# A change to a kernel

A Trainium2 kernel in raw Bass for eight cores. Each change is traced through the code before it is run; then its result is given, and at the end why.

## The inputs

From the reference program:

~~~python
D_MODEL = 1024
BATCH = 16
SEQ = 2048
DEPTH = 1
SB_HEADS = 8
SB_HEAD_DIM = 64
MLA_HEADS = 8
MLA_NOPE_DIM = 64
MLA_ROPE_DIM = 32
MLA_V_DIM = 64
Q_LORA_RANK = 384
KV_LORA_RANK = 256
D_FF = 2816
CONV_WIDTH = 3
BLOCK_Q = 128
ROPE_BASE = 10000.0
EPS = 1e-6
SB_WIDTH = SB_HEADS * SB_HEAD_DIM
MLA_WIDTH = MLA_HEADS * MLA_V_DIM
MIX_WIDTH = SB_WIDTH + MLA_WIDTH
IN_COLS = 3 * SB_WIDTH + Q_LORA_RANK + KV_LORA_RANK + MLA_ROPE_DIM
MLA_QK_DIM = MLA_NOPE_DIM + MLA_ROPE_DIM
def setup_inputs(seed: int = 0) -> dict:
    key = jax.random.key(seed)
    ks = jax.random.split(key, 20)
    f32 = jnp.float32
    def nrm(k, shape, fan_in):
        return jax.random.normal(k, shape, f32) * (fan_in ** -0.5)
    def gain(k, shape):
        return 1.0 + 0.02 * jax.random.normal(k, shape, f32)
    x = jax.random.normal(ks[0], (BATCH, SEQ, D_MODEL), f32)
    offset = jax.random.randint(ks[1], (BATCH, 1), 0, 1024, dtype=jnp.int32)
    positions = (jnp.arange(SEQ, dtype=jnp.int32)[None, :] + offset).astype(jnp.int32)
    return {
        "x": x,
        "positions": positions,
        "g_mix": gain(ks[2], (DEPTH, D_MODEL)),
        "w_in": nrm(ks[3], (DEPTH, D_MODEL, IN_COLS), D_MODEL),
        "g_cq": gain(ks[4], (DEPTH, Q_LORA_RANK)),
        "w_uq": nrm(ks[5], (DEPTH, Q_LORA_RANK, MLA_HEADS * MLA_QK_DIM), Q_LORA_RANK),
        "g_ckv": gain(ks[6], (DEPTH, KV_LORA_RANK)),
        "w_ukv": nrm(ks[7], (DEPTH, KV_LORA_RANK, MLA_HEADS * (MLA_NOPE_DIM + MLA_V_DIM)), KV_LORA_RANK),
        "g_sb_out": gain(ks[8], (DEPTH, SB_WIDTH)),
        "g_mla_out": gain(ks[9], (DEPTH, MLA_WIDTH)),
        "w_out": nrm(ks[10], (DEPTH, MIX_WIDTH, D_MODEL), MIX_WIDTH),
        "g_ffn": gain(ks[11], (DEPTH, D_MODEL)),
        "w_up": nrm(ks[12], (DEPTH, D_MODEL, 2 * D_FF), D_MODEL),
        "conv_w": nrm(ks[13], (DEPTH, CONV_WIDTH, 2 * D_FF), CONV_WIDTH),
        "conv_b": 0.01 * jax.random.normal(ks[14], (DEPTH, 2 * D_FF), f32),
        "w_down": nrm(ks[15], (DEPTH, D_FF, D_MODEL), D_FF),
        "g_final": gain(ks[16], (D_MODEL,)),
    }
~~~

## The kernel

This version passes the check below. Parts that the changes do not touch are left out, as marked.

~~~python
import contextlib
import math
import numpy as np
import ml_dtypes
import concourse.bass as bass
import concourse.mybir as mybir
from concourse.bass_utils import run_bass_kernel_spmd
F32 = mybir.dt.float32
BF16 = mybir.dt.bfloat16
I32 = mybir.dt.int32
U8 = mybir.dt.uint8
AF = mybir.ActivationFunctionType
ALU = mybir.AluOpType
D = 1024
NCORES = 8
EPS = 1e-6
DFF = 2816
NJ = DFF // 128
SB_SCALE = 64 ** -0.5
MLA_SCALE = 96 ** -0.5
TWO_PI = 2.0 * math.pi
CW1 = 6.28125
CW2 = TWO_PI - CW1
PI_SAFE = 3.1415925
WSLOTS = 4
WCOLS = 11 * 256
class Arena:
    def __init__(self, ap, limit):
        self.ap, self.off, self.limit = ap, 0, limit
# ... lines 30 to 44 left out
    def __init__(self):
        self.taken = [0] * 8
        self.filled = [0] * 8
        self.at = {}
    def use(self, key, bank, takers=1):
        self.filled[bank] += 1
        before = self.taken[bank]
        self.taken[bank] += takers
        self.at[key] = (bank, before, self.filled[bank], self.taken[bank])
class Tally:
    def __init__(self):
        self.n, self.at = 0, {}
    def add(self, key):
        self.n += 1
        self.at[key] = self.n
def build_program(S, NSEQ):
    NB = S // 128
    NT = S // 512
    NU = NSEQ * NT
    assert S % 512 == 0
    nc = bass.Bass("TRN2", target_bir_lowering=False, dynamic_dma_scratch_size=2048)
    def din(name, shape, dt):
        return nc.dram_tensor(name, list(shape), dt, kind="ExternalInput").ap()
    def scratch(name, shape):
        return nc.dram_tensor(name, list(shape), BF16).ap()
# ... lines 70 to 81 left out
    gfin_d = din("g_final", [128, D], F32)
    cw_d = din("cw", [128, 2 * NJ * 4], F32)
    cb_d = din("cbf", [128, 5 * 128], BF16)
    invf_d = din("invf", [128, 16], F32)
    out_d = nc.dram_tensor("out", [NSEQ, S, D], F32, kind="ExternalOutput").ap()
    W16 = {name: scratch("b_" + name, [rows * 128, cols]) for name, rows, cols in (
        ("in", 9, 2048), ("uq", 1, 3 * 768), ("ukv", 1, 2 * 1024), ("out", 4, 2048), ("up", NJ, 2048), ("dn", 8, WCOLS))}
    W32 = {"in": win_d, "uq": wuq_d, "ukv": wukv_d, "out": wout_d, "up": wup_d, "dn": wdn_d}
    WC = {"in": 2048, "uq": 3 * 768, "ukv": 2 * 1024, "out": 2048, "up": 2048, "dn": WCOLS}
    ksb_d = scratch("k_sb", [NSEQ, 4, 128, S])
    vsb_d = scratch("v_sb", [NSEQ, 4, 128, NB * 128])
    kml_d = scratch("k_ml", [NSEQ, 8, 96, S])
    vml_d = scratch("v_ml", [NSEQ, 8, 128, NB * 65])
    def sb_pieces(T):
        return [(pair, hh, kb, max(0, (kb - 4 * T) * 128))
                for pair in range(4) for kb in range(4 * T + 3, -1, -1) for hh in range(2)]
    def ml_pieces(T):
        return [(h, kb, max(0, (kb - 4 * T) * 128)) for h in range(8) for kb in range(4 * T + 3, -1, -1)]
    SBP = [sb_pieces(T) for T in range(NT)]
    MLP = [ml_pieces(T) for T in range(NT)]
    def lags(t, n, k):
        return [t - lag if 0 <= t - lag < n else None for lag in range(k)]
    COST = {"tr": 480, "c": 2240, "ctr": 300, "qk": 1720, "v": 1760, "mA": 920, "mC": 480, "otr": 480,
            "op": 1760, "htr": 480, "ug": 1720, "uv": 1720, "dn": 2400}
    def y_p1(u):
        st = [("norm", u, 0), ("xload", u, 2), ("norm", u, 1), ("xload", u, 3), ("tr", u, 0), ("norm", u, 2),
              ("tr", u, 1), ("norm", u, 3), ("tr", u, 2)]
        if u == 0:
            st.append(("tab", 0, 0))
        return st + [("c", u, 0), ("tr", u, 3), ("c", u, 1), ("ctr", u, 0), ("c", u, 2), ("ctr", u, 1), ("c", u, 3),
                     ("ctr", u, 2)]
    def y_qkv(u):
        st = [("qk", u, 4), ("ctr", u, 3), ("qk", u, 5), ("krope", u, 0), ("qk", u, 6), ("qk", u, 7), ("kstore", u, 0)]
        st += [("qk", u, oc) for oc in range(4)]
        return st + [("v", u, i) for i in range(4)] + [("vstore", u, 0)]
    def y_pro_qkv(u, n):
        return [("on", u, 0), ("qk", n, 4), ("ctr", n, 3), ("on", u, 1), ("qk", n, 5), ("otr", u, 0), ("krope", n, 0),
                ("on", u, 2), ("qk", n, 6), ("otr", u, 1), ("qk", n, 7), ("kstore", n, 0), ("on", u, 3), ("otr", u, 2),
                ("op", u, 0), ("qk", n, 0), ("otr", u, 3), ("op", u, 1), ("qk", n, 1), ("op", u, 2), ("op", u, 3),
                ("op", u, 4), ("qk", n, 2), ("op", u, 5), ("hn", u, 0), ("qk", n, 3), ("op", u, 6), ("hn", u, 1),
                ("op", u, 7), ("htr", u, 0), ("hn", u, 2), ("htr", u, 1), ("hn", u, 3), ("v", n, 0),
                ("v", n, 1), ("htr", u, 2), ("v", n, 2), ("v", n, 3), ("vstore", n, 0), ("htr", u, 3)]
    def y_mp(u):
        st = []
        for t in range(8 + 2):
            if 0 <= t - 1 < 8:
                st.append(("mB", u, t - 1))
            if 0 <= t - 2 < 8:
                st.append(("mC", u, t - 2))
            if t < 8:
                st.append(("mA", u, t))
        return st + [("mstore", u, 0)]
    def y_pro(u):
        st = [("on", u, 0), ("on", u, 1), ("otr", u, 0), ("on", u, 2), ("otr", u, 1), ("on", u, 3), ("otr", u, 2),
              ("otr", u, 3)]
        st += [("op", u, i) for i in range(5)]
        st += [("hn", u, 0), ("op", u, 5), ("hn", u, 1), ("htr", u, 0), ("op", u, 6), ("hn", u, 2), ("htr", u, 1),
               ("op", u, 7), ("hn", u, 3), ("htr", u, 2), ("htr", u, 3)]
        return st
    def y_up(u):
        st = [("hc", u, 0)] if u % NT else []
        for j in range(NJ + 1):
            if j < NJ:
                st.append(("ug", u, j))
            if j:
                st.append(("cv", u, j - 1))
            if j < NJ:
                st += [("uv", u, j), ("cg", u, j)]
            if j:
                st.append(("gt", u, j - 1))
        return st
    def y_down(u):
        st = [("dn", u, i) for i in range(12)]
        st += [("dn", u, 12), ("dn", u, 13), ("en", u, 0), ("dn", u, 14), ("en", u, 1), ("dn", u, 15), ("en", u, 2),
               ("en", u, 3)]
        return st
    def woven(xs, ys):
        def placed(items, cost):
            total = sum(cost) or 1
            at, out = 0, []
            for it, c in zip(items, cost):
                out.append(((at + c / 2) / total, it))
                at += c
            return out
        px = placed(xs, [it[3] for it in xs])
        py = placed(ys, [COST.get(it[0], 1) for it in ys])
        return [it for _, it in sorted(px + py, key=lambda p: p[0])]
    def x_sb(u):
        p = SBP[u % NT]
        out = []
        for t in range(len(p) + 4):
            f = 512 - p[min(t, len(p) - 1)][3]
            out += [("sa", u, t, f), ("sb", u, t, 3 * f)]
        return out
    def x_ml(u):
        p = MLP[u % NT]
        out = []
        for t in range(len(p) + 2):
            f = 512 - p[min(t, len(p) - 1)][2]
            out += [("ma", u, t, f), ("mb", u, t, f)]
        return out
    ORDER = [("xload", 0, 0), ("xload", 0, 1)] + y_p1(0) + y_qkv(0)
    for u in range(NU):
        nx = u + 1 < NU
        ys = [("xload", u + 1, 0), ("xload", u + 1, 1)] if nx else []
        ys += y_mp(u)
        if u >= 2:
            ys += y_down(u - 2)
        ys += y_p1(u + 1) if nx else []
        ys += [("xl", u - 1, i) for i in range(4)] if u >= 1 else []
        if nx and u >= 1:
            ys += y_pro_qkv(u - 1, u + 1)
        elif nx:
            ys += y_qkv(u + 1)
        else:
            ys += y_pro(u - 1)
        ORDER += woven(x_sb(u), ys)
        ORDER += woven(x_ml(u), y_up(u - 1) if u >= 1 else [])
    ORDER += y_down(NU - 2) if NU >= 2 else []
    ORDER += [("xl", NU - 1, i) for i in range(4)] + y_pro(NU - 1) + y_up(NU - 1) + y_down(NU - 1)
    bk = Banks()
    xseq, sp_c, lks_c, lkz_c, kcp_c, xn_c, gt_c, lin_c, hal_c = (Tally() for _ in range(9))
    xn_slot, xn_before = {}, {}
    xn_ring = []
    TRN = {"norm": "tr", "on": "otr", "hn": "htr"}
    slab_no, slab_end, slab_src = {}, [], []
    sb_no, sb_list = {}, []
    a_no, a_list = {}, []
    kv_no, kv_end = {}, []
    ny = 0
    def ybank(key, takers=1):
        nonlocal ny
        bk.use(key, 5 + ny % 3, takers)
        ny += 1
    def slab(item, group, row, end):
        slab_no.setdefault(item, []).append(len(slab_end))
        slab_end.append(end)
        slab_src.append((group, row))
    for it in ORDER:
        kind, u, i = it[0], it[1], it[2]
        b, T = divmod(u, NT)
        if kind == "sa":
            ps = SBP[T]
            s0, _, _, s3 = lags(i, len(ps), 4)
            if s0 is not None:
                pair, hh, kb, ql = ps[s0]
                sb_no[(u, s0)] = len(sb_list)
                sb_list.append((u, s0))
                bk.use((u, "z", s0), s0 % 4)
                if hh == 0 and kb == 4 * T + 3:
                    lkz_c.add((u, pair, 0))
                    lkz_c.add((u, pair, 1))
                    kv_no[(u, "s", pair)] = len(kv_end)
                    kv_end.append((u, "o", pair))
            if s3 is not None and ps[s3][2] > 0:
                lks_c.add((u, s3))
        elif kind == "sb":
            ps = SBP[T]
            _, s1, s2, s3, s4 = lags(i, len(ps), 5)
            if s1 is not None:
                sp_c.add((u, s1))
            if s2 is not None:
                bk.use((u, "c", s2), s2 % 4)
            if s3 is not None:
                a_no[(u, "s", s3)] = len(a_list)
                a_list.append((u, "s", s3))
            if s4 is not None and ps[s4][1] == 0 and ps[s4][2] == 4 * T + 3:
                bk.use((u, "o", ps[s4][0]), 4)
        elif kind == "ma":
            ps = MLP[T]
            s0, s1 = lags(i, len(ps), 2)
            if s0 is not None:
                bk.use((u, "mz", s0), s0 % 3)
                if ps[s0][1] == 4 * T + 3:
                    kv_no[(u, "m", ps[s0][0])] = len(kv_end)
                    kv_end.append((u, "mo", ps[s0][0]))
            if s1 is not None:
                a_no[(u, "m", s1)] = len(a_list)
                a_list.append((u, "m", s1))
        elif kind == "mb":
            ps = MLP[T]
            s2 = lags(i, len(ps), 3)[2]
            if s2 is not None and ps[s2][1] == 4 * T + 3:
                bk.use((u, "mo", ps[s2][0]), 3 + ps[s2][0] % 2)
        elif kind in TRN:
            if kind == "norm":
                xseq.add((u, i))
            n = len(xn_ring)
            xn_slot[(kind, u, i)] = n % 3
            xn_before[(kind, u, i)] = xn_ring[n - 3] if n >= 3 else None
            xn_ring.append((u, TRN[kind], i))
            xn_c.add((kind, u, i))
        elif kind in ("tr", "ctr", "otr", "htr"):
            ybank((u, kind, i))
        elif kind == "c":
# ... lines 277 to 281 left out
            ybank((u, "cb", i), 2)
        elif kind == "qk":
            if i % 2 == 0:
                slab(it, "in", 3 + i // 2, (u, "qk", i + 1))
            ybank((u, "qk", i), 2 if i < 4 else 1)
        elif kind == "v":
            if i == 0:
# ... lines 289 to 297 left out
        elif kind == "mB":
            kcp_c.add((u, i))
        elif kind == "mC":
            ybank((u, "mtr", i))
        elif kind == "op":
# ... lines 303 to 306 left out
        elif kind in ("ug", "uv"):
# ... lines 308 to 310 left out
        elif kind in ("cg", "cv"):
# ... lines 312 to 314 left out
        elif kind == "gt":
            gt_c.add((u, i))
        elif kind == "dn":
            if i % 4 == 0:
                slab(it, "dn", i // 2, (u, "dn", i + 3))
                slab(it, "dn", i // 2 + 1, (u, "dn", i + 3))
            ybank((u, "dn", i))
    at = bk.at
    NW = len(slab_end)
# ... lines 324 to 329 left out
    with contextlib.ExitStack() as es:
        def sbt(name, shape, dt):
            return es.enter_context(nc.sbuf_tensor(name, list(shape), dt))
        def sem(name):
            return es.enter_context(nc.semaphore(name))
        ARENA_BYTES = 221 * 1024 + 512
# ... lines 336 to 365 left out
        LKS = [arena.take([128, 512], BF16) for _ in range(4)]
# ... lines 367 to 402 left out
        banks = [es.enter_context(nc.psum_tensor("pb%d" % i, [128, 512], F32)) for i in range(8)]
# ... lines 404 to 429 left out
        for u, what, p in a_list:
            T = u % NT
# ... lines 432 to 434 left out
            else:
                h, kb, ql = MLP[T][p]
                end = (u, "mo", h) if kb == 0 else None
            if end is None:
                n_av += 1
                a_end.append((d_av, n_av))
            else:
                a_end.append((full[at[end][0]], at[end][2]))
        def is_full(eng, key):
            i, _, n, _ = at[key]
            eng.wait_ge(full[i], n)
            return banks[i]
        def is_taken(eng, key):
            i, _, _, n = at[key]
            eng.wait_ge(free[i], n)
        def freed(key):
            return free[at[key][0]]
        def wait_sp(eng, u, p):
            eng.wait_ge(d_sp, sp_c.at[(u, p)])
        def wait_a(eng, u, what, p):
            is_taken(eng, (u, "c" if what == "s" else "mz", p))
        def wait_av(eng, k):
            if k >= 0:
                s, v = a_end[k]
                eng.wait_ge(s, v)
        def slots_free(done, nw):
            return nw < NW and (nw < WSLOTS or slab_end[nw - WSLOTS] in done)
        def slot_is_free(eng, nw):
            if nw >= WSLOTS:
                is_full(eng, slab_end[nw - WSLOTS])
                old = slab_src[nw - WSLOTS]
                if first[old] == nw - WSLOTS:
                    eng.wait_ge(st_w[nw % WSLOTS], 16 * sum(1 for n in first.values() if n % WSLOTS == nw % WSLOTS and n < nw))
        def slab_landed(eng, n):
            casts = sum(1 for m in first.values() if m % WSLOTS == n % WSLOTS and m <= n)
            if first[slab_src[n]] == n:
                eng.wait_ge(l_c[n % WSLOTS], 16 * casts)
            else:
                eng.wait_ge(l_w[n % WSLOTS], 16 * (n // WSLOTS + 1 - casts))
        def ends_of(it):
            kind, u, i = it[0], it[1], it[2]
            if kind == "c":
                return [(u, "ca", i), (u, "cb", i)]
            if kind == "mA":
                return [(u, "mq", i), (u, "mkv", i)]
            return [(u, kind, i)]
        def wait_conv(eng, u, j, half):
            b, T = divmod(u, NT)
            if T:
                eng.wait_ge((d_cg, d_cv)[half], (b * (NT - 1) + T - 1) * NJ + j + 1)
            else:
                is_taken(eng, (u, ("ug", "uv")[half], j))
        class Own:
            def __init__(self, eng, sem_):
                self.eng, self.sem, self.n = eng, sem_, 0
            def settle(self, ins):
                ins.then_inc(self.sem)
                self.n += 1
                self.eng.wait_ge(self.sem, self.n)
        def tensor_program(pe):
            pe.wait_ge(k_cbf, 16)
            def fill(key):
                i, n, _, _ = at[key]
                if n:
                    pe.wait_ge(free[i], n)
                return banks[i]
            def landed(it):
                for n in slab_no.get(it, []):
                    slab_landed(pe, n)
            def wv(n, rows, cols):
                return wsl[n % WSLOTS][:, 0:rows * cols].rearrange("p (a b) -> p a b", a=rows)
            for it in ORDER:
                kind, u, i = it[0], it[1], it[2]
                b, T = divmod(u, NT)
                landed(it)
                if kind == "sa":
                    ps = SBP[T]
                    s0 = lags(i, len(ps), 1)[0]
                    if s0 is not None:
                        pair, hh, kb, ql = ps[s0]
                        kn = kv_no[(u, "s", pair)]
                        p = fill((u, "z", s0))
                        if hh == 0 and kb == 4 * T + 3:
                            pe.wait_ge(l_k[kn % 2], 16 * (kn // 2 + 1))
                            if pair == 0:
                                for oc in range(4):
                                    is_taken(pe, (u, "qk", oc))
                        ins = pe.matmul(p[:, 0:512 - ql], lhsT=kslot[kn % 2][:, kb * 128:(kb + 1) * 128], rhs=Qz[u % 2][:, 2 * pair + hh, ql:512],
                                        start=True, stop=kb < 4 * T, skip_group_check=True)
# ... lines 524 to 526 left out
                elif kind == "sb":
                    ps = SBP[T]
                    _, _, s2, _, s4 = lags(i, len(ps), 5)
                    if s2 is not None:
                        pair, hh, kb, ql = ps[s2]
                        n = 512 - ql
# ... lines 533 to 540 left out
                        ins.then_inc(full[at[(u, "c", s2)][0]])
                    if s4 is not None:
                        pair, hh, kb, ql = ps[s4]
                        k = a_no[(u, "s", s4)]
# ... lines 545 to 550 left out
                        for q in range(ql // 128, 4):
                            last = kb == 0 and hh == 1 and q == 3
                            ins = pe.matmul(banks[4][:, q * 128 + hh * 64:q * 128 + hh * 64 + 64], lhsT=a_sb[k % 4][:, q * 128 - ql:q * 128 - ql + 128],
                                            rhs=vslot[kn % 2][:, kb * 128 + hh * 64:kb * 128 + hh * 64 + 64],
                                            start=opens and q == ql // 128, stop=last, skip_group_check=True)
                        ins.then_inc(full[4] if kb == 0 and hh == 1 else d_av)
                elif kind == "ma":
                    ps = MLP[T]
                    s0 = lags(i, len(ps), 1)[0]
                    if s0 is not None:
                        h, kb, ql = ps[s0]
                        kn = kv_no[(u, "m", h)]
# ... lines 563 to 573 left out
                elif kind == "mb":
                    ps = MLP[T]
                    s2 = lags(i, len(ps), 3)[2]
                    if s2 is not None:
                        h, kb, ql = ps[s2]
                        k = a_no[(u, "m", s2)]
# ... lines 580 to 586 left out
                        for q in range(ql // 128, 4):
                            last = kb == 0 and q == 3
                            ins = pe.matmul(banks[ob][:, q * 65:q * 65 + 65], lhsT=a_sb[k % 4][:, q * 128 - ql:q * 128 - ql + 128],
                                            rhs=vslot[kn % 2][:, kb * 65:kb * 65 + 65],
                                            start=opens and q == ql // 128, stop=last, skip_group_check=True)
                        ins.then_inc(full[ob] if kb == 0 else d_av)
                elif kind in ("tr", "otr", "htr"):
                    key = (u, kind, i)
                    src = {"tr": "norm", "otr": "on", "htr": "hn"}[kind]
                    ptr = fill(key)[:].bitcast(BF16)
                    pe.wait_ge(d_xn, xn_c.at[(src, u, i)])
# ... lines 598 to 601 left out
                elif kind == "c":
                    is_taken(pe, (u, "tr", i))
                    if i == 0:
                        c0, c1, c2 = slab_no[it]
# ... lines 606 to 614 left out
                    ins.then_inc(full[at[(u, "cb", i)][0]])
                elif kind == "ctr":
                    key = (u, "ctr", i)
                    ptr = fill(key)[:].bitcast(BF16)
                    is_taken(pe, (u, "ca", i))
# ... lines 620 to 622 left out
                    ins.then_inc(full[at[key][0]])
                elif kind == "qk":
                    key = (u, "qk", i)
                    if i % 2 == 0:
                        wqk = wv(slab_no[it][0], 8, 256)
# ... lines 628 to 640 left out
                elif kind == "mA":
                    blk, g = divmod(i, 2)
                    if i == 0:
                        wq, wkv = wv(slab_no[it][0], 3, 768), wv(slab_no[it][1], 2, 1024)
                        for j in range(4):
                            is_taken(pe, (u, "ctr", j))
                    pq, pkv = fill((u, "mq", i)), fill((u, "mkv", i))
                    for kc in range(3):
# ... lines 649 to 652 left out
                    ins.then_inc(full[at[(u, "mkv", i)][0]])
                elif kind == "mC":
                    key = (u, "mtr", i)
                    ptr = fill(key)[:].bitcast(BF16)
# ... lines 657 to 664 left out
                elif kind == "op":
# ... lines 666 to 668 left out
                    if half == 0:
                        is_taken(pe, (u, "otr", blk))
                    p = fill((u, "op", i))
                    for q in range(2):
                        for kc in range(8):
                            ins = pe.matmul(p[:, q * 256:(q + 1) * 256], lhsT=oT[:, kc, blk * 128:(blk + 1) * 128], rhs=wo[q][:, kc, :], start=(kc == 0), stop=(kc == 7))
                    ins.then_inc(full[at[(u, "op", i)][0]])
                elif kind in ("ug", "uv"):
                    if kind == "ug":
                        wu = wv(slab_no[it][0], 8, 256)
                        if i == 0:
                            for blk in range(4):
                                is_taken(pe, (u, "htr", blk))
                    part = 0 if kind == "ug" else 1
                    p = fill((u, kind, i))
                    for kc in range(8):
                        ins = pe.matmul(p[:], lhsT=wu[:, kc, part * 128:(part + 1) * 128], rhs=hF[:, kc, :], start=(kc == 0), stop=(kc == 7))
                    ins.then_inc(full[at[(u, kind, i)][0]])
                elif kind == "dn":
                    q, blk = divmod(i, 4)
                    if blk == 0:
                        wd = [wv(n, 11, 256) for n in slab_no[it]]
                    if i == 0:
                        pe.wait_ge(d_gt, gt_c.at[(u, NJ - 1)])
                    p = fill((u, "dn", i))
                    for j in range(NJ):
                        ins = pe.matmul(p[:, 0:256], lhsT=gT[:, j, blk * 128:(blk + 1) * 128], rhs=wd[j // 11][:, j % 11, :], start=(j == 0), stop=(j == NJ - 1))
                    ins.then_inc(full[at[(u, "dn", i)][0]])
        def scalar_program(act):
            own = Own(act, s_act)
            def evac(key, dst, src, scale=None):
                is_full(act, key)
                if scale is None:
                    ins = act.activation(out=dst, in_=src, func=AF.Copy)
                else:
                    ins = act.activation(out=dst, in_=src, func=AF.Copy, scale=scale)
                ins.then_inc(freed(key))
            def evac_tr(key, dst, parts):
                p = banks[at[key][0]][:].bitcast(BF16)[:, 0:parts * 128]
                evac(key, dst, p.rearrange("p (a b) -> p a b", a=parts))
            def rstd(dst, mid, src):
                own.settle(act.activation(out=mid, in_=src, func=AF.Ln, bias=EPS))
                return act.activation(out=dst, in_=mid, func=AF.Exp, scale=-0.5)
            act.wait_ge(k_cw, 16)
            for it in ORDER:
                kind, u, i = it[0], it[1], it[2]
                b, T = divmod(u, NT)
                if kind == "sa":
                    ps = SBP[T]
                    s1 = lags(i, len(ps), 2)[1]
                    if s1 is not None:
                        n = 512 - ps[s1][3]
                        g = sb_no[(u, s1)]
                        p = is_full(act, (u, "z", s1))
                        if g >= 2:
                            act.wait_ge(d_sp, g - 1)
                        act.activation(out=e_sb[g % 2][:, 0:n], in_=p[:, 0:n], func=AF.Exp).then_inc(freed((u, "z", s1)))
                elif kind == "sb":
                    ps = SBP[T]
                    _, s1, _, s3, _ = lags(i, len(ps), 5)
                    if s3 is not None:
                        n = 512 - ps[s3][3]
                        k = a_no[(u, "s", s3)]
                        p = is_full(act, (u, "c", s3))
                        wait_av(act, k - 4)
                        act.activation(out=a_sb[k % 4][:, 0:n], in_=p[:, 0:n], func=AF.Exp).then_inc(freed((u, "c", s3)))
                    if s1 is not None:
                        n = 512 - ps[s1][3]
                        g = sb_no[(u, s1)]
                        is_taken(act, (u, "z", s1))
                        if g >= 3:
                            u3, p3 = sb_list[g - 3]
                            is_full(act, (u3, "c", p3))
                            if (u3, p3) in lks_c.at:
                                act.wait_ge(d_lks, lks_c.at[(u3, p3)])
                        act.activation(out=sp_sb[g % 3][:, 0:n], in_=e_sb[g % 2][:, 0:n], func=AF.Ln, bias=1.0).then_inc(d_sp)
                elif kind == "ma":
                    ps = MLP[T]
                    s1 = lags(i, len(ps), 2)[1]
                    if s1 is not None:
                        n = 512 - ps[s1][2]
                        k = a_no[(u, "m", s1)]
                        p = is_full(act, (u, "mz", s1))
                        wait_av(act, k - 4)
                        act.activation(out=a_sb[k % 4][:, 0:n], in_=p[:, 0:n], func=AF.Exp, scale=MLA_SCALE).then_inc(freed((u, "mz", s1)))
                elif kind == "tab":
                    for bb in range(NSEQ):
                        for which, dst in ((0, sin_t[bb]), (1, cos_t[bb])):
                            act.wait_ge(d_trv, 2 * bb + which + 1)
                            act.activation(out=dst, in_=rt1, func=AF.Sin).then_inc(d_trig)
                elif kind == "norm":
                    n = xseq.at[(u, i)] - 1
                    c = (n % 8) * 4
# ... lines 762 to 765 left out
                    rstd(stat[:, c + 2:c + 3], stat[:, c + 1:c + 2], stat[:, c:c + 1]).then_inc(d_rms)
                elif kind == "tr" and i % 2 == 0:
                    evac_tr((u, "tr", i), hT[:, :, i * 128:(i + 1) * 128], 8)
                elif kind == "c":
                    scs = sc[i % 2]
# ... lines 771 to 780 left out
                    rstd(scs[:, 4:6], scs[:, 2:4], scs[:, 0:2]).then_inc(d_crms)
                elif kind == "ctr" and i % 2 == 0:
                    evac_tr((u, "ctr", i), cT[:, :, i * 128:(i + 1) * 128], 5)
                elif kind == "qk":
                    key = (u, "qk", i)
                    p = banks[at[key][0]]
                    if i < 4:
# ... lines 788 to 795 left out
                elif kind == "mB":
# ... lines 797 to 807 left out
                    act.activation(out=ktm[s][:, :, 0:64], in_=kvv[:, :, 0:64], func=AF.Copy).then_inc(d_mcopy)
                elif kind == "mC" and i % 2 == 0:
                    blk, g = divmod(i, 2)
                    key = (u, "mtr", i)
# ... lines 812 to 816 left out
                    act.activation(out=kmst[0:96, g * 4:g * 4 + 4, blk * 128:(blk + 1) * 128], in_=ptr[0:96, 512:1024].rearrange("p (a b) -> p a b", a=4), func=AF.Copy).then_inc(freed(key))
                elif kind == "on":
                    if i == 0:
                        if u >= 1:
# ... lines 821 to 828 left out
                    rstd(sos[:, 4:6], sos[:, 2:4], sos[:, 0:2]).then_inc(d_oms)
                elif kind == "otr" and i % 2 == 0:
                    evac_tr((u, "otr", i), oT[:, :, i * 128:(i + 1) * 128], 8)
                elif kind == "hn":
                    n = u * 4 + i
                    c = 32 + (n % 4) * 4
                    is_taken(act, (u, "op", 4 + i))
                    own.settle(act.activation(out=junk, in_=x1[:, i, :], func=AF.Square, scale=D ** -0.5, accum_out=stat[:, c:c + 1]))
                    rstd(stat[:, c + 2:c + 3], stat[:, c + 1:c + 2], stat[:, c:c + 1]).then_inc(d_hms)
                elif kind == "htr" and i % 2 == 0:
                    evac_tr((u, "htr", i), hF[:, :, i * 128:(i + 1) * 128], 8)
                elif kind in ("cg", "cv"):
                    half = 0 if kind == "cg" else 1
                    key = (u, "ug" if half == 0 else "uv", i)
                    cj = i * 2 + half
                    dst = (cg if half == 0 else cv)[i % 2]
                    p = is_full(act, key)
                    if u * NJ + i >= 2:
                        act.wait_ge(d_gt, u * NJ + i - 1)
                    act.activation(out=dst, in_=p[:], func=AF.Identity, scale=cw[:, cj, 2:3], bias=cw[:, cj, 3:4]).then_inc(d_lin)
                    if T < NT - 1:
                        if i == 0 and half == 0 and T:
                            act.wait_ge(d_hc, b * (NT - 1) + T)
                        act.activation(out=halo[:, cj, :], in_=p[:, 510:512], func=AF.Copy).then_inc(d_hal)
                elif kind == "gt":
                    wait_conv(act, u, i, 0)
                    if u * NJ + i >= 2:
                        act.wait_ge(d_sg, u * NJ + i - 1)
                    act.activation(out=th[i % 2], in_=cg[i % 2], func=AF.Tanh, scale=0.5).then_inc(d_th)
                elif kind == "en":
                    n = u * 4 + i
                    c = 64 + (n % 4) * 4
                    if i == 0:
                        act.wait_ge(d_sg, (u + 1) * NJ)
                    is_taken(act, (u, "dn", 12 + i))
                    own.settle(act.activation(out=junk, in_=x1[:, i, :], func=AF.Square, scale=D ** -0.5, accum_out=stat[:, c:c + 1]))
                    rstd(stat[:, c + 2:c + 3], stat[:, c + 1:c + 2], stat[:, c:c + 1]).then_inc(d_yms)
        def vector_program(dve):
            own = Own(dve, s_dve)
            def evac(key, dst, src, scale=None):
                is_full(dve, key)
                if scale is None:
                    ins = dve.tensor_copy(dst, src)
                else:
                    ins = dve.tensor_scalar(out=dst, in0=src, scalar1=scale, scalar2=None, op0=ALU.mult)
                ins.then_inc(freed(key))
            def evac_tr(key, dst, parts):
                p = banks[at[key][0]][:].bitcast(BF16)[:, 0:parts * 128]
                evac(key, dst, p.rearrange("p (a b) -> p a b", a=parts))
            def mul(out, a, b_, op=ALU.mult):
                return dve.tensor_tensor(out=out, in0=a, in1=b_, op=op)
            def xn_free(k):
                if xn_before[k] is not None:
                    is_full(dve, xn_before[k])
                return xn[xn_slot[k]]
            dve.wait_ge(k_gmix, 16)
            for it in ORDER:
                kind, u, i = it[0], it[1], it[2]
                b, T = divmod(u, NT)
                if kind == "sa":
                    ps = SBP[T]
                    s3 = lags(i, len(ps), 4)[3]
                    if s3 is not None:
                        pair, hh, kb, ql = ps[s3]
                        if kb > 0:
                            g = sb_no[(u, s3)]
                            lk = LKS[(pair % 2) * 2 + hh]
                            wait_sp(dve, u, s3)
                            is_full(dve, (u, "c", s3))
                            if kb == 4 * T + 3:
                                dve.wait_ge(d_lkz, lkz_c.at[(u, pair, hh)])
                            else:
                                dve.wait_ge(d_lks, lks_c.at[(u, s3 - 2)])
                            mul(lk[:, ql:512], lk[:, ql:512], sp_sb[g % 3][:, 0:512 - ql], ALU.add).then_inc(d_lks)
                elif kind == "sb":
                    ps = SBP[T]
                    s4 = lags(i, len(ps), 5)[4]
                    if s4 is not None and ps[s4][1] == 1 and ps[s4][2] == 0:
                        pair = ps[s4][0]
                        if u >= 2 and pair == 0:
                            dve.wait_ge(d_xn, xn_c.at[("on", u - 2, 3)])
                        evac((u, "o", pair), o_sb[u % 2][:, :, pair * 128:(pair + 1) * 128], banks[4][:].rearrange("p (a b) -> p a b", a=4))
                elif kind == "mb":
                    ps = MLP[T]
                    s2 = lags(i, len(ps), 3)[2]
                    if s2 is not None and ps[s2][1] == 0:
                        h = ps[s2][0]
                        key = (u, "mo", h)
                        ov = is_full(dve, key)[:, 0:260].rearrange("p (a b) -> p a b", a=4)
                        if u >= 1 and h == 0:
                            dve.wait_ge(d_xn, xn_c.at[("on", u - 1, 3)])
                        rs = rec[h % 4]
                        own.settle(dve.reciprocal(rs, ov[:, :, 64]))
                        mul(o_ml[:, :, h * 64:(h + 1) * 64], ov[:, :, 0:64], rs.unsqueeze(2).to_broadcast([128, 4, 64])).then_inc(freed(key))
                elif kind == "tab":
                    dve.wait_ge(k_invf, 16)
                    for bb in range(NSEQ):
                        dve.wait_ge(l_pos, 16 * (bb + 1))
                        own.settle(dve.tensor_copy(posf, posi))
                        own.settle(mul(ang, invf.unsqueeze(1).to_broadcast([128, NB, 16]), posf.unsqueeze(2).to_broadcast([128, NB, 16])))
                        for which, shift in ((0, 0.0), (1, 0.25)):
                            own.settle(dve.tensor_scalar(out=rt0, in0=ang, scalar1=1.0 / TWO_PI, scalar2=shift, op0=ALU.mult, op1=ALU.add))
                            own.settle(dve.tensor_copy(ki, rt0))
                            own.settle(dve.tensor_copy(rt0, ki))
# ... lines 933 to 936 left out
                            if which == 1:
                                own.settle(dve.tensor_scalar(out=rt1, in0=rt1, scalar1=math.pi / 2, scalar2=None, op0=ALU.add))
                            dve.tensor_scalar(out=rt1, in0=rt1, scalar1=PI_SAFE, scalar2=-PI_SAFE, op0=ALU.min, op1=ALU.max).then_inc(d_trv)
                elif kind == "norm":
                    n = xseq.at[(u, i)] - 1
                    c = (n % 8) * 4
                    dve.wait_ge(d_rms, n + 1)
                    dst = xn_free(it)
                    dve.scalar_tensor_tensor(out=dst, in0=xt[n % 2], scalar=stat[:, c + 2:c + 3], in1=gmix, op0=ALU.mult, op1=ALU.mult).then_inc(d_xn)
                elif kind == "tr" and i % 2 == 1:
                    evac_tr((u, "tr", i), hT[:, :, i * 128:(i + 1) * 128], 8)
                elif kind == "c":
                    n = u * 4 + i
# ... lines 950 to 953 left out
                    if i >= 2:
                        is_full(dve, (u, "ctr", i - 2))
                    for nm, lo, hi, s_ in (("ca", 0, 384, 4), ("cb", 384, 640, 5)):
                        key = (u, nm, i)
# ... lines 958 to 960 left out
                        ins.then_inc(freed(key))
                elif kind == "ctr" and i % 2 == 1:
                    evac_tr((u, "ctr", i), cT[:, :, i * 128:(i + 1) * 128], 5)
                elif kind == "krope":
                    if u == 0:
# ... lines 966 to 976 left out
                    mul(kro[:, :, 16:32], rq[2], rq[3], ALU.add).then_inc(d_kro)
                elif kind == "qk":
                    key = (u, "qk", i)
                    p = banks[at[key][0]]
                    if i < 4:
# ... lines 982 to 990 left out
                elif kind == "mB":
# ... lines 992 to 1012 left out
                    dve.tensor_copy(vmst4[:, g * 4:g * 4 + 4, blk, 0:64], kvv[:, :, 64:128]).then_inc(freed(key))
                elif kind == "mC" and i % 2 == 1:
                    blk, g = divmod(i, 2)
                    key = (u, "mtr", i)
# ... lines 1017 to 1021 left out
                    dve.tensor_copy(kmst[0:96, g * 4:g * 4 + 4, blk * 128:(blk + 1) * 128], ptr[0:96, 512:1024].rearrange("p (a b) -> p a b", a=4)).then_inc(freed(key))
                elif kind == "on":
                    if u == 0 and i == 0:
                        dve.wait_ge(k_gob, 16)
# ... lines 1026 to 1031 left out
                    ins.then_inc(d_xn)
                elif kind == "otr" and i % 2 == 1:
                    evac_tr((u, "otr", i), oT[:, :, i * 128:(i + 1) * 128], 8)
                elif kind == "op":
                    half, blk = divmod(i, 4)
# ... lines 1037 to 1041 left out
                    mul(xs, p[:], xs, ALU.add).then_inc(freed(key))
                elif kind == "hn":
                    n = u * 4 + i
                    if n == 0:
# ... lines 1046 to 1049 left out
                    dve.scalar_tensor_tensor(out=dst, in0=x1[:, i, :], scalar=stat[:, c + 2:c + 3], in1=gffn, op0=ALU.mult, op1=ALU.mult).then_inc(d_xn)
                elif kind == "htr" and i % 2 == 1:
                    evac_tr((u, "htr", i), hF[:, :, i * 128:(i + 1) * 128], 8)
                elif kind == "hc":
                    dve.wait_ge(d_hal, (b * (NT - 1) + T) * NJ * 2)
# ... lines 1055 to 1076 left out
                elif kind == "gt":
                    dve.wait_ge(d_th, u * NJ + i + 1)
                    s = i % 2
                    dve.scalar_tensor_tensor(out=cg[s], in0=th[s], scalar=1.0, in1=cg[s], op0=ALU.add, op1=ALU.mult).then_inc(d_sg)
                elif kind == "dn":
                    q, blk = divmod(i, 4)
                    key = (u, "dn", i)
                    p = is_full(dve, key)
                    xs = x1[:, blk, q * 256:(q + 1) * 256]
# ... lines 1086 to 1093 left out
        def pool_program(pool):
            done = set()
            nw = 0
            def weights():
                nonlocal nw
                while slots_free(done, nw):
                    group, row = slab_src[nw]
                    if first[(group, row)] == nw:
                        slot_is_free(pool, nw)
                        pool.dma_start(out=wsl[nw % WSLOTS][:, 0:WC[group]], in_=W32[group][row * 128:(row + 1) * 128, :]).then_inc(l_c[nw % WSLOTS], 16)
                    nw += 1
# ... lines 1105 to 1107 left out
            pool.memset(vmst.rearrange("p a b -> p (a b)"), 1.0).then_inc(k_vone)
            for it in ORDER:
                kind, u, i = it[0], it[1], it[2]
                b, T = divmod(u, NT)
                if kind == "sa":
                    ps = SBP[T]
                    s0 = lags(i, len(ps), 1)[0]
                    if s0 is not None and ps[s0][1] == 0 and ps[s0][2] == 4 * T + 3:
                        pair = ps[s0][0]
                        gp = u * 4 + pair
# ... lines 1118 to 1139 left out
        def sync_program(sp):
            known, done = set(), set()
            nw = 0
            def weights():
                nonlocal nw
                while slots_free(done, nw):
                    group, row = slab_src[nw]
                    if first[(group, row)] != nw:
                        if group not in known:
                            for slot, n in last_store[group].items():
                                sp.wait_ge(st_w[slot], 16 * n)
                            known.add(group)
                        slot_is_free(sp, nw)
                        sp.dma_start(out=wsl[nw % WSLOTS][:, 0:WC[group]], in_=W16[group][row * 128:(row + 1) * 128, :]).then_inc(l_w[nw % WSLOTS], 16)
                    nw += 1
            def keep(it):
                for n in slab_no.get(it, []):
                    group, row = slab_src[n]
                    if first[(group, row)] == n:
                        slab_landed(sp, n)
                        sp.dma_start(out=W16[group][row * 128:(row + 1) * 128, :], in_=wsl[n % WSLOTS][:, 0:WC[group]]).then_inc(st_w[n % WSLOTS], 16)
            def load_kv(u, what, i):
# ... lines 1162 to 1165 left out
                L = 512 * (T + 1)
# ... lines 1167 to 1178 left out
            def kv_after(u, what, i):
                seq = [("s", k) for k in range(4)] + [("m", k) for k in range(8)]
                n = u * 12 + seq.index((what, i)) + 2
                if n < NU * 12:
                    u2, k = divmod(n, 12)
                    load_kv(u2, *seq[k])
            weights()
            for it in ORDER:
                kind, u, i = it[0], it[1], it[2]
                b, T = divmod(u, NT)
                keep(it)
                if kind == "xload":
                    n = u * 4 + i
                    tb = T * 4 + i
                    if n >= 2:
                        sp.wait_ge(d_xn, xn_c.at[("norm", (n - 2) // 4, (n - 2) % 4)])
                    if i < 2 and u >= 3:
                        is_full(sp, (u - 3, "op", 7))
# ... lines 1197 to 1213 left out
                elif kind == "kstore":
                    for oc in range(4, 8):
                        is_taken(sp, (u, "qk", oc))
                    sp.dma_start(out=ksb_d[b, :, :, T * 512:(T + 1) * 512].rearrange("a p c -> p a c"), in_=kst).then_inc(st_k, 16)
                elif kind == "vstore":
# ... lines 1219 to 1230 left out
                elif kind == "sb":
                    ps = SBP[T]
                    s4 = lags(i, len(ps), 5)[4]
                    if s4 is not None and ps[s4][1] == 1 and ps[s4][2] == 0:
                        kv_after(u, "s", ps[s4][0])
                elif kind == "mb":
                    ps = MLP[T]
                    s2 = lags(i, len(ps), 3)[2]
                    if s2 is not None and ps[s2][1] == 0:
                        kv_after(u, "m", ps[s2][0])
                elif kind == "xl":
                    tb = T * 4 + i
                    if u:
# ... lines 1244 to 1251 left out
            for i in range(4):
                sp.wait_ge(st_y[i], 16 * NU)
        with nc.Block() as block:
            block.tensor(tensor_program)
# ... lines 1256 to 1262 left out
    def slabs(w, cols):
        k, n = w.shape
        return np.ascontiguousarray(w.reshape(k // 128, 128, n // cols, cols).transpose(2, 1, 0, 3).reshape(n // cols * 128, k // 128 * cols))
# ... lines 1266 to 1282 left out
    def bc(v):
        return np.ascontiguousarray(np.broadcast_to(np.asarray(v, f32)[None, :], (128, v.shape[0])))
# ... lines 1285 to 1311 left out
_PROG_CACHE = {}
def kernel(**inputs):
    x = np.asarray(inputs["x"], np.float32)
    pos = np.asarray(inputs["positions"], np.int32)
    B, S, _ = x.shape
# ... lines 1317 to 1323 left out
    NB = S // 128
    in_maps = []
    for c in range(ncores):
# ... lines 1327 to 1329 left out
        m["pos"] = np.ascontiguousarray(p)
        in_maps.append(m)
    res = run_bass_kernel_spmd(nc, in_maps, core_ids=list(range(ncores)))
    out = np.concatenate([np.asarray(r["out"], np.float32) for r in res.results], axis=0)
    return out
~~~

## The check

Each version is built for the chip and then run in the instruction-level simulator with its race detector on. The run must end, and the outputs must be finite and agree with the reference within bounds. A version can fail by a data race, a semaphore race, a deadlock, NaN or inf, wrong values, a read of memory that it has not written, or a refusal by the build. The simulator fills memory that was never written with NaN and refuses most reads of bytes that still belong to an earlier tile.

## Change 1, to the kernel above

~~~diff
--- before.py
+++ after.py
@@ -124,10 +124,10 @@
     def y_mp(u):
         st = []
         for t in range(8 + 2):
+            if 0 <= t - 2 < 8:
+                st.append(("mC", u, t - 2))
             if 0 <= t - 1 < 8:
                 st.append(("mB", u, t - 1))
-            if 0 <= t - 2 < 8:
-                st.append(("mC", u, t - 2))
             if t < 8:
                 st.append(("mA", u, t))
         return st + [("mstore", u, 0)]
@@ -155,6 +155,22 @@
         st += [("dn", u, 12), ("dn", u, 13), ("en", u, 0), ("dn", u, 14), ("en", u, 1), ("dn", u, 15), ("en", u, 2),
                ("en", u, 3)]
         return st
+    TWO = ("tr", "c", "ctr", "qk", "v", "mC", "otr", "htr", "op", "dn")
+    def ahead(ys):
+        needs = {"tr": "norm", "otr": "on", "htr": "hn", "ctr": "e_c", "c": "e_tr"}
+        out, last = [], None
+        for it in ys:
+            if it[0] in TWO:
+                need = (needs.get(it[0]), it[1], it[2])
+                here = len(out) if last is None else last
+                if need in out:
+                    here = max(here, out.index(need) + 1)
+                out.insert(here, it)
+                last = len(out)
+                out.append(("e_" + it[0], it[1], it[2]))
+            else:
+                out.append(it)
+        return out
     def woven(xs, ys):
         def placed(items, cost):
             total = sum(cost) or 1
@@ -180,7 +196,7 @@
             f = 512 - p[min(t, len(p) - 1)][2]
             out += [("ma", u, t, f), ("mb", u, t, f)]
         return out
-    ORDER = [("xload", 0, 0), ("xload", 0, 1)] + y_p1(0) + y_qkv(0)
+    ORDER = ahead([("xload", 0, 0), ("xload", 0, 1)] + y_p1(0) + y_qkv(0))
     for u in range(NU):
         nx = u + 1 < NU
         ys = [("xload", u + 1, 0), ("xload", u + 1, 1)] if nx else []
@@ -195,10 +211,10 @@
             ys += y_qkv(u + 1)
         else:
             ys += y_pro(u - 1)
-        ORDER += woven(x_sb(u), ys)
+        ORDER += woven(x_sb(u), ahead(ys))
         ORDER += woven(x_ml(u), y_up(u - 1) if u >= 1 else [])
-    ORDER += y_down(NU - 2) if NU >= 2 else []
-    ORDER += [("xl", NU - 1, i) for i in range(4)] + y_pro(NU - 1) + y_up(NU - 1) + y_down(NU - 1)
+    ORDER += ahead(y_down(NU - 2)) if NU >= 2 else []
+    ORDER += ahead([("xl", NU - 1, i) for i in range(4)] + y_pro(NU - 1)) + y_up(NU - 1) + ahead(y_down(NU - 1))
     bk = Banks()
     xseq, sp_c, lks_c, lkz_c, kcp_c, xn_c, gt_c, lin_c, hal_c = (Tally() for _ in range(9))
     xn_slot, xn_before = {}, {}
@@ -712,6 +728,9 @@
             act.wait_ge(k_cw, 16)
             for it in ORDER:
                 kind, u, i = it[0], it[1], it[2]
+                if kind in TWO:
+                    continue
+                kind = kind.removeprefix("e_")
                 b, T = divmod(u, NT)
                 if kind == "sa":
                     ps = SBP[T]
@@ -884,6 +903,9 @@
             dve.wait_ge(k_gmix, 16)
             for it in ORDER:
                 kind, u, i = it[0], it[1], it[2]
+                if kind in TWO:
+                    continue
+                kind = kind.removeprefix("e_")
                 b, T = divmod(u, NT)
                 if kind == "sa":
                     ps = SBP[T]
~~~

### Trace

1. Hunks in order.
- `y_mp`: per trip the list becomes mC(t-2), mB(t-1), mA(t). This touches the y banks 5, 6, 7 and the per-head staging.
- `TWO` / `ahead`: splits ten kinds into a tensor item, moved forward, and an `e_` marker left in place.
- Three `ORDER` edits: `ahead` is applied to the prologue, the sb-woven lists and the tail. `y_up` is left alone.
- ACT and DVE loops: skip the `TWO` kinds and strip `e_`. PE, Pool and SP loops are unchanged.

2. What `ahead` builds. After `out.insert(here, it)`, `last = len(out)` is the index where the `e_` marker is then appended. The next TWO item goes to at least that index, so it lands just before the previous item's marker. PE therefore runs one item ahead, and the relative order of all TWO items is kept. Item k follows marker k-2 and precedes marker k-1.

3. Are the new kinds handled everywhere? The tally loop matches `"tr"`, `"c"` and so on, never `"e_c"`, so each bank use is counted once, in PE order. `ends_of` of a marker yields a key such as (u,"e_c",i) that no `slab_end` holds. `slab_no.get` of a marker is empty. In ACT and DVE `"en"` has no `e_` prefix, so it survives `removeprefix`. `xn_free(it)` is called with norm items, which keep their names. The PE branches do not match a marker.

4. Run y_p1 by hand: norm0 tr0 xload norm1 xload tr1 e_tr0 norm2 tr2 e_tr1 norm3 c0 e_tr2 tr3 e_c0 c1 e_tr3 ctr0 e_c1 c2 e_ctr0 ctr1 e_c2 c3 e_ctr1 ctr2 e_c3. With banks A, B, C: tr0=A, tr1=B, tr2=C, c0=(A,B). c0 must see tr0 and tr1 taken, and both markers stand before it. tr3=C needs e_tr2, which is before it. c1=(A,B) needs e_c0, before it; ctr0=C needs e_tr3, before it; c2 needs e_c1, before it. DVE's `is_full(dve, (u, "ctr", i - 2))` at e_c2 needs ctr0, issued earlier. No cycle in this stretch.

5. Single-bank runs (qk, v, op, dn, otr, htr): item k refills the bank of item k-3, whose marker precedes it. op blk waits `is_taken(pe, (u, "otr", blk))`. In `y_pro`, op0 stands before e_otr3 but after e_otr0, and op3 comes after e_otr3. htr0 goes after hn0 through `needs`. dn0 waits `d_gt` from an earlier segment.

6. Does an early evacuation overwrite hT, cT, oT or hF? `evac_tr` waits only on its own transpose's `full`. The Trainium skill (TensorE page) states that MATMULs start and complete in program order, so that `full` covers every earlier matmul on PE. v(u), mA(u), op(u-1) and ug(u-1) still precede the corresponding new transposes, since `ahead` never crosses a segment or an earlier TWO item, and the mA items precede the y_p1 transposes. The old readers are finished by then.

7. mC has no entry in `needs`, so it deserves a run. The list is mA0 mB0 mA1 mC0 mC1 e0 mB1 mA2 mC2 e1 mB2 mA3 mC3 … mA7 mC7 e6 mB7 e7. PE's mC1 now stands before mB1, which feeds it. Question: does mC1 read unwritten staging? The mC waits (lines 657 to 664) are left out. The printed part gives a bank wait: with mq0=5, mkv0=6, mq1=7, mkv1=5, mtr0=6, mtr1=7, mtr1 needs mq1 taken. The printed tally `kcp_c.add((u, i))` at mB is indexed by (u,i), not by list place, so moving mC does not alter a wait keyed on it. Nothing printed shows such a wait lost.

8. Can mC_k, blocked on mB_k, deadlock? In the y list, ACT and DVE reach mB_k after e_mC(k-1), which needs mC_(k-1), issued earlier on PE. mB_k itself needs mA_k, also earlier: mA2 precedes mC2, mA7 precedes mC7. For later trips the banks settle to mA=5,6 and mC=7; mC_k needs e_(k-1), and mA_(k+1) needs mB_k. Neither is behind PE's blocked item in a circle.

9. But `woven` puts sb items between mC_k and mB_k. PE skips none of them, so an ACT or DVE sb item there that needs a PE item also there would close a cycle. ACT's sa t needs z of t-1 and its sb t needs c from PE's sb t-1. DVE's sa t+1 needs c of t-2, produced by PE's sb t. DVE's pair-end sb t needs `o` from PE's own sb t. The gaps need numbers.

10. The window in y cost runs from mC_k's centre to mB_k's: 240+1+0.5 = 241.5. With two xloads, window k starts at 2563+1402(k-1). From x positions, sb t to sa t+1 is 2f wide where f is constant: 256 for f=128, 1024 for f=512.

11. u=0: x total 49152, y total about 44132, ratio 1.114, width 269. Windows start at 2855, 4416, 5978, 7539, 9101, 10662, 12224. sb centres are 2688, 4032, 5568, 7424, 9472, 10560, 11072, 11904, 12928. None lies within a window; the pair-end sb, t=11, is at 12928, after 12493. Closed for u=0.

12. Others. u=1: ratio 1.85, width 446, windows 4735 to 20721, within pair 0 (26624); steps there have f≥384, so gaps of at least 768. u=2 and 6: ratio 1.79, width 433, gaps likewise. u=3: ratio 2.45, width 590, first window at 6267, where f=512. u=4: ratio 0.49, width 118, below 256, and its last window ends near 5500, before 12928. u=5: ratio 1.14, width 276, first window 2925 to 3201, between sb 2688 and sa 3264; later gaps are at least 768. u=7: ratio 3.64, width 878 against 1024; its windows end near 40800 of a 59392 pair, before any pair end. No window holds both ends of a dependency.

13. Slabs: TWO order is kept and mA0 still comes before every TWO item of its list, so slab numbers and `slab_end` precede their reuse as before. SP and Pool wait by `is_full` on PE items already earlier in `ORDER`. `free` increments on one bank stay chained, as each fill waits for the preceding taking.

14. Weighing: no fault is established. The riskiest new access is mC_k ahead of mB_k; the weave distances leave no cycle. The left-out mC and mB lines carry the remaining doubt. The forecast is that the check is passed.

Verdict before the run: it passes the check (chance of passing: 80 in 100).

### Result

The version passed the check. It also gave the right result on a Trainium2 chip.

## Why change 1 passed

A near version deadlocked:

~~~text
DeadlockException: Deadlock detected!
simulate(): machine quiescent with 5 timeline(s) still parked — deadlock:
  Core 0: PE waits for DVE, DVE waits for PE.
  Core 0: PE is stuck at I-633 (EventSemaphore, just before kernel.py:614): d_xn (Sem160) is 4 and must be >= 5. DVE I-36757 (TensorScalarPtr, kernel.py:965) would add 1, but comes 9 instructions after I-36748, where DVE is stuck; 91 more instructions would add to it.
  Core 0: DVE is stuck at I-36748 (EventSemaphore, just before kernel.py:888): full4 (Sem104) is 0 and must be >= 1. PE I-649 (Matmult, kernel.py:567) would add 1, but comes 16 instructions after I-633, where PE is stuck; 63 more instructions would add to it.
[cut]
~~~

From that version to this one:

~~~diff
--- before.py
+++ after.py
@@ -158,11 +158,13 @@
     TWO = ("tr", "c", "ctr", "qk", "v", "mC", "otr", "htr", "op", "dn")
     def ahead(ys):
+        needs = {"tr": "norm", "otr": "on", "htr": "hn", "ctr": "e_c", "c": "e_tr"}
         out, last = [], None
         for it in ys:
             if it[0] in TWO:
-                if last is None:
-                    out.append(it)
-                else:
-                    out.insert(last, it)
+                need = (needs.get(it[0]), it[1], it[2])
+                here = len(out) if last is None else last
+                if need in out:
+                    here = max(here, out.index(need) + 1)
+                out.insert(here, it)
                 last = len(out)
                 out.append(("e_" + it[0], it[1], it[2]))
~~~

In the near version every TWO item after the first of its list went to `out.insert(last, it)`. For u=0 the y list ends its mB/mC part with `mB7 e_mC7 mstore norm0`, so `("tr", 1, 0)` went before `e_mC7`, ahead of its own `("norm", 1, 0)`. With the printed costs and a scale of 49152/44132, tr0 sits at about 12760 and norm0 at about 13030. The first pair-end `sb` (t=11) sits between, at 12928.

The message fits. PE waits for `d_xn` 4 >= 5: four norms of u=0 are counted and norm (1,0) is the fifth, so the wait for 5 is that of tr0, `("tr", 1, 0)`. DVE is stuck before that norm on `full4` >= 1, the bank 4 evacuation, whose matmul stands behind PE's wait.

The passing version looks up `needs` and takes `here = max(here, out.index(need) + 1)`. norm0 then sits near 12495 and tr0 near 12763. DVE reaches the norm before the pair-end evacuation, and PE is not held across it.

The rule comes from the code and the message: each engine walks `ORDER` in order, so an item moved before its producer closes a cycle when something between them makes the producer's engine wait for an item of the waiting engine behind the moved one. From mC1 on, mC still stands before its mB without a `needs` entry. Recounted positions show no pair-end `sb` between the two; an ordinary `sb` can fall there (u=1, t=6 at 7424, between about 7325 and 7771), but it makes neither ACT nor DVE wait for a PE item behind mC.

The trace in hindsight. Steps 9 to 12 ask the right question for mC and mB. Their recounted figures hold: width 241.5, y total 44132, windows 2855 to 12224, `sb` 12928.

Step 2 is false where it says "it lands just before the previous item's marker": when the need stands later, the item lands behind that marker. tr0 follows norm0, behind `e_mC7`, as step 4's own list needs. For the same reason the end of step 2, that item k "precedes marker k-1", is false for tr0. That case decides the near version, and the trace named `needs` only in step 5's "through `needs`" and in step 7, for mC, without tying it to the pair-end `sb`.

Steps 7 and 14 rest on the left-out mC and mB lines; step 7's start at bank 5 is also assumed. The pass settles the doubt about a lost wait there for this run.

To carry over. When items are hoisted in an order that several in-order engines share, check that each stays behind its producer, or that nothing placed between the two makes the producer's engine wait for an item of the consumer's engine behind the hoisted one.
